# A change to a kernel

A Trainium2 kernel in raw Bass. Each change is traced through the code before it is run; then its result is given, and at the end why.

## The inputs

From the reference program:

~~~python
D_MODEL = 1024
BATCH = 1
SEQ = 256
DEPTH = 2
GRID_W = 64
CTX_LEN = 256
N_DIFF_HEADS = 6
DIFF_HEAD_DIM = 64
DIFF_V_DIM = 2 * DIFF_HEAD_DIM
N_FOURIER_GROUPS = 4
FOURIER_GROUP_DIM = 64
ATTN_QK_W = N_DIFF_HEADS * 2 * DIFF_HEAD_DIM
ATTN_V_W = N_DIFF_HEADS * DIFF_V_DIM
FOURIER_W = N_FOURIER_GROUPS * FOURIER_GROUP_DIM
EVEN_IN_W = 2 * ATTN_QK_W + ATTN_V_W + FOURIER_W
EVEN_MIX_W = ATTN_V_W + FOURIER_W
CONV_K = 3
N_EXPERTS = 16
EC_CAPACITY_FACTOR = 2
D_EXPERT = 1024
ROPE_BASE = 10000.0
Q_BLOCK = 128
EPS = 1e-6
N_EVEN = (DEPTH + 1) // 2
N_ODD = DEPTH // 2
DEPTH_2 = 1
N_MEM = 256
MIX_WIDTH = D_MODEL
M_HEADS = 4
M_WIDTH = MIX_WIDTH // 2
M_DV = M_WIDTH // M_HEADS
M_DK = M_DV // 2
CONV_K_2 = 4
CHUNK = 64
F_BIAS_LO = 3.0
F_BIAS_HI = 6.0
A_HEADS = 4
A_DV = 128
A_WIDTH = A_HEADS * A_DV
Q_LORA = 256
KV_LORA = 128
NOPE_DIM = 128
ROPE_DIM = 64
A_QK = NOPE_DIM + ROPE_DIM
ROPE_THETA = 10000.0
IN_COLS = sum(IN_SPLITS)
X_HEADS = 4
X_HD = 128
def setup_inputs(seed=0):
    out = dict(first_inputs(seed))
    for name, value in second_inputs(seed + 1).items():
        if name != "x":
            out[name + "_2"] = value
    return out
def setup_inputs(seed=0):
    import zlib
    import numpy as np
    out = dict(_drawn_inputs(seed))
    spreads = {}
    factors = {'norm_mix': 3.496,
     'norm_ffn': 4.217,
     'attn_q_norm': 8.0,
     'attn_k_norm': 8.0,
     'lam_k1': 4.058,
     'lam_q2': 4.459,
     'lam_k2': 6.682,
     'attn_subln': 5.81,
     'norm_mix_g_2': 2.934,
     'conv_b_2': 5.713,
     'b_igate_2': 197.112,
     'm_out_g_2': 29.011,
     'cq_norm_g_2': 7.738,
     'ckv_norm_g_2': 4.293,
     'qk_norm_q_2': 6.693,
     'qk_norm_k_2': 7.789,
     'a_out_g_2': 18.761,
     'norm_x_g_2': 8.0,
     'norm_mem_g_2': 8.0,
     'xq_norm_g_2': 8.0,
     'xk_norm_g_2': 8.0,
     'norm_ffn_g_2': 13.04}
    for name, (base, spread) in spreads.items():
        noise = np.random.default_rng([zlib.crc32(name.encode()), seed]).standard_normal(out[name].shape)
        drawn = base * np.exp(spread * noise) if base else spread * noise
        out[name] = __import__('jax').numpy.asarray(drawn.astype(out[name].dtype))
    for name, factor in factors.items():
        out[name] = (out[name] * factor).astype(out[name].dtype)
    return out
~~~

## The kernel

This version passes the check below. Parts that the changes do not touch are left out, as marked.

~~~python
from contextlib import ExitStack
import numpy as np
import concourse.bass as bass
from concourse import mybir
ALU = mybir.AluOpType
ACT = mybir.ActivationFunctionType
AX = mybir.AxisListType.X
F32 = mybir.dt.float32
F32R = mybir.dt.float32r
I32 = mybir.dt.int32
P = 128
D = 1024
SEQ = 256
TT = SEQ // P
KD = D // P
EPS = 1e-6
NEXP = 16
CAP = 2 * SEQ // NEXP
# ... lines 19 to 22 left out
LAM_INIT = 0.8 - 0.6
PI = float(np.pi)
TABLE = {}
# ... lines 26 to 32 stand in the diff
ROWS = {}
_at = 0
for _name, _n in (("norm_mix", 16), ("norm_ffn", 16), ("norm_mix_g_2", 8), ("norm_x_g_2", 8),
# ... lines 36 to 42 left out
def constant_table():
    t = np.zeros((P, TABLE_COLS), np.float32)
    def put(name, a):
        at, n = TABLE[name]
        t[:, at:at + n] = np.asarray(a, np.float64).reshape(-1, n)
    p = np.arange(P)
    put("ident", np.eye(P))
    put("rank", np.tile(np.arange(1, CAP + 1), (P, 1)))
    tok = p[:, None] + P * np.arange(TT)[None, :]
    inv = (np.float32(10000.0) ** (-np.arange(16, dtype=np.float32) / np.float32(16))).astype(np.float32)
    ar = (tok // 64).astype(np.float32)[..., None] * inv
    ac = (tok % 64).astype(np.float32)[..., None] * inv
    put("cos", np.cos(np.concatenate([ar, ar, ac, ac], -1).astype(np.float64)).reshape(P, 128))
    put("sin", np.sin(np.concatenate([-ar, ar, -ac, ac], -1).astype(np.float64)).reshape(P, 128))
    ang = 2 * np.pi * ((tok[..., None] * np.arange(SEQ)) % SEQ) / SEQ
    put("dft_cos", np.cos(ang).reshape(P, 512) / 128.0)
    put("dft_sin", np.sin(ang).reshape(P, 512) / 128.0)
    same = (p[:, None] // 64) == (p[None, :] // 64)
    ang = 2 * np.pi * ((p[:, None] % 64) * (p[None, :] % 64) % 64) / 64
    put("grp_cos", np.where(same, np.cos(ang), 0.0))
# ... lines 63 to 68 stand in the diff
    pick = np.zeros((P, 4, P))
    for h in range(4):
        pick[h, h] = 1.0
    put("pick", pick.reshape(P, 512))
    pick = np.zeros((P, 4, P))
    for j in range(4):
        pick[32 * j, j] = 1.0
    put("pick_ada", pick.reshape(P, 512))
    return t
class Signal:
    def __init__(self, sem):
        self.sem, self.given, self.taken = sem, 0, {}
    def give(self, ins):
        self.given += 1
        ins.then_inc(self.sem, 1)
        return self.given
    def take(self, eng, n=1):
        self.taken[eng.engine] = self.taken.get(eng.engine, 0) + n
        eng.wait_ge(self.sem, self.taken[eng.engine])
# ... lines 88 to 93 left out
def weight_units(w):
    units = []
    def rows(name, a, first, n):
# ... lines 97 to 104 left out
    def ada(l, ch):
        rows(f"ada{l}.{ch}", w["ada_w"][l][:, ch * D:(ch + 1) * D], 0, 4)
    for ch in (0, 1):
# ... lines 108 to 111 left out
    for ch in range(2, 6):
# ... lines 113 to 117 left out
    for ch in range(6):
# ... lines 119 to 142 left out
def build(nc, w, out):
    ctx = ExitStack()
    with ctx:
        def sb(name, shape, dt=F32):
            return ctx.enter_context(nc.sbuf_tensor(name, shape, dt))
        def sem(name):
            return ctx.enter_context(nc.semaphore(name))
        with nc.sbuf_tensor("ring_split", [P, SLOTS, UNIT], F32R) as ring_split:
            pass
        ring = sb("ring", [P, SLOTS, UNIT])
        table = sb("table", [P, TABLE_COLS])
        x = sb("x", [P, TT, D])
        xn = sb("xn", [P, TT, D])
        hT = sb("hT", [P, KD, SEQ])
        vec = sb("vec", [P, NROWS])
        cond = sb("cond", [P, KD, 32])
        ada_row = sb("ada_row", [P, 6, 256])
# ... lines 160 to 168 stand in the diff
        with nc.sbuf_tensor("scratch_split", [P, 13824], F32R) as scratch_split:
            pass
        scratch = sb("scratch", [P, 13824])
        def carve(base, kb, *shape, parts=P):
            n = int(np.prod(shape))
            at = int(kb * 256)
            v = base[0:parts, at:at + n]
            if len(shape) == 1:
                return v
            names = "abcd"[:len(shape)]
            return v.rearrange(f"p ({' '.join(names)}) -> p {' '.join(names)}",
                               **{c: s for c, s in zip(names, shape)})
        S = scratch[:, :]
        XN = xn[:, :, :].rearrange("p t d -> p (t d)")
        HT = hT[:, :, :].rearrange("p k s -> p (k s)")
        TB = table[:, :]
        GT = gate[:, :]
        def tab(name, *shape):
            at, n = TABLE[name]
            v = table[:, at:at + n]
            if not shape:
                return v
            names = "abcd"[:len(shape)]
            return v.rearrange(f"p ({' '.join(names)}) -> p {' '.join(names)}",
                               **{c: s for c, s in zip(names, shape)})
        ident = tab("ident")
        vec_rows, cond_rows = carve(S, 8, P), carve(S, 9, P, parts=16)
        cos1, sin1 = tab("cos", TT, 64), tab("sin", TT, 64)
        dft_cos, dft_sin = tab("dft_cos", TT, SEQ), tab("dft_sin", TT, SEQ)
        mask_q, mask_k = tab("mask_q", TT, SEQ), tab("mask_k", TT, SEQ)
        zeros = mask_k[:, 0, P:SEQ]
        pick, pick_ada = tab("pick", 4, P), tab("pick_ada", 4, P)
        st_at = [0]
        def stat(n):
# ... lines 203 to 205 left out
            return st[:, a:a + n]
        def vcol(name, k=0, n=1):
            at = ROWS[name][0] + k
            return vec[:, at:at + n]
# ... lines 210 to 215 stand in the diff
        f0 = carve(S, 30, TT, 256)
        k0T, q0T = carve(S, 32, HD, 512), carve(S, 44, HD, SEQ)
        spec, w0T = carve(S, 50, 2, 2, SEQ), carve(S, 6, 2, 4, P)
# ... lines 219 to 222 left out
        take_p, take_w = carve(S, 16, TT, NEXP, CAP), carve(S, 20, TT, NEXP, CAP)
        xs = carve(S, 24, KD, CAP)
        w_rep = carve(S, 25, TT, 4, CAP)
        silu_s, act_s = carve(S, 26, 256), carve(S, 27, 256)
        actT = carve(S, 28, 2, P)
        comb = carve(S, 29, SEQ)
        y_s = carve(S, 30, D)
        aff = carve(S, 35, TT, NEXP)
        affT = carve(S, 36, 2, SEQ, parts=16)
# ... lines 232 to 237 stand in the diff
        vm, og = carve(S, 9, TT, 4, 129), carve(S, 14, TT, 512)
        cq, ckv = carve(S, 18, TT, 256), carve(S, 20, TT, 128)
        kr = carve(S, 21, TT, 64)
        cqT, ckvT = carve(S, 22, 2, SEQ), carve(S, 24, 1, SEQ)
        qa, kv = carve(S, 25, TT, 768), carve(S, 31, TT, 1024)
        qmT, kmT = carve(S, 39, 4, SEQ, parts=64), carve(S, 43, 4, SEQ, parts=64)
        kaT, qaT = carve(S, 47, 4, SEQ), carve(XN, 0, 4, SEQ)
        qrT, krT = carve(GT, 0, 4, SEQ, parts=64), carve(S, 51, SEQ, parts=64)
        hm, oa = carve(S, 0, TT, 512), carve(S, 4, TT, 512)
        g_rows = carve(TB, TABLE["dft_cos"][0] / 256.0, 4, SEQ, parts=4)
        g_rows2 = carve(S, 24, 4, SEQ, parts=4)
        sq_t = carve(S, 20, 2, 512)
        trig = tab("cos", 2, TT, 32)
        trig_t = tab("sin", 2, TT, 32)
# ... lines 252 to 258 left out
        hid_hi, hid_lo = carve(SR, 24, 2, 2, SEQ), carve(SR, 28, 2, 2, SEQ)
        banks = [ctx.enter_context(nc.psum_tensor(f"bank{b}", [P, 512], F32)) for b in range(8)]
        landed = [sem(f"landed{s}") for s in range(SLOTS)]
# ... lines 262 to 268 stand in the diff
        def sig(name):
            if name not in signals:
                signals[name] = Signal(sem(name))
            return signals[name]
        place, turns, nxt, ada_open = {}, [0] * 8, [0], [True]
        def tile(pe, name, bank=None):
            if bank is None:
                if nxt[0] % 8 == 7 and ada_open[0]:
                    nxt[0] += 1
                bank = nxt[0] % 8
                nxt[0] += 1
            if turns[bank]:
                pe.wait_ge(free[bank], turns[bank])
            turns[bank] += 1
            assert name not in place, name
            place[name] = (bank, turns[bank])
            return banks[bank]
        def done(name, ins):
            ins.then_inc(full[place[name][0]], 1)
        def product(eng, name):
            b, n = place[name]
            eng.wait_ge(full[b], n)
            return banks[b]
        def copied(eng, name):
            b, n = place[name]
            eng.wait_ge(free[b], n)
        def empty(eng, name, ins):
            b, n = place[name]
            ins.then_inc(free[b], 1)
            eng.wait_ge(free[b], n)
# ... lines 299 to 349 left out
        MOE_READ = sem("moe_read")
        gathered, xs_scaled = sem("gathered"), sem("xs_scaled")
        xs_ready, rep_ready = sem("xs_ready"), sem("rep_ready")
        rep_turned, comb_ready = sem("rep_turned"), sem("comb_ready")
        silu_ready, act_ready = sem("silu_ready"), sem("act_ready")
        act_turned, actT_ready = sem("act_turned"), sem("actT_ready")
        y_left, y_right, combined = sem("y_left"), sem("y_right"), sem("combined")
# ... lines 357 to 387 left out
        def pe_ada(pe, l, ch, u):
# ... lines 389 to 393 left out
            for a in range(2):
                k = 2 * u + a
                for j in range(4):
                    mm = nc.tensor.matmul(T[32 * j:32 * j + 32, c0:c0 + 256], cond[:, k, :],
                                          W[:, a, j * 256:j * 256 + 256], start=(k == 0), stop=(k == 7))
            if u == 3 and ch % 2:
                done(name, mm)
                unit_done_with((f"ada{l}.{ch}", u), name)
            else:
                unit_done((f"ada{l}.{ch}", u), mm)
        def pe_ada_cols(pe, l, n):
            for c in ((0,), (1, 2))[n]:
                copied(pe, f"ada{l}.{c}")
            T = tile(pe, f"adaT{l}.{n}")
            for i in range(4):
                ch, b = 3 * n + i // 2, i % 2
# ... lines 410 to 418 stand in the diff
                done(f"gate{l}.{ch}.{n}", mm)
        def pe_attend(pe, name, n_it, keys, score, value, lag=1):
            def scores(i):
                T = tile(pe, f"{name}s{i}")
                mm = score(T, i)
                done(f"{name}s{i}", mm)
            def turn(i):
# ... lines 426 to 428 left out
                for b in range(keys(i)):
                    mm = nc.tensor.transpose(T[:, b * P:(b + 1) * P], e[:, b * P:(b + 1) * P], ident)
                done(f"{name}p{i}", mm)
# ... lines 432 to 447 left out
        def pe_split_unit(pe, p, n):
            sig("w_split").take(pe)
            release[seat[SPLIT_ORDER[p][n]]] = (sig("w_split").sem, sig("w_split").taken[pe.engine])
            return [z[n % 2].rearrange("p (k n) -> p k n", k=KD) for z in w_parts[p]]
        def pe_turned_split(pe, p, n, name, h, bank=None):
# ... lines 453 to 461 left out
            done(name, mm)
            b, c = place[name]
            unit_parts_read[p][n] = (full[b], c)
        def pe_natural_split(pe, p, n, name, h):
            hi, lo = pe_split_unit(pe, p, n)
            T = tile(pe, name)
            for t in range(TT):
                for k in range(KD):
                    for i, (ht, wt) in enumerate(((h[0], hi), (h[0], lo), (h[1], hi))):
                        mm = nc.tensor.matmul(T[:, t * 256:t * 256 + 256], ht[:, k, t * P:(t + 1) * P],
                                              wt[:, k, :], start=(k + i == 0), stop=(k == KD - 1 and i == 2))
            done(name, mm)
            b, c = place[name]
# ... lines 475 to 501 stand in the diff
            sig("take_ready").take(pe)
# ... lines 503 to 508 stand in the diff
                for k in range(KD):
                    for t in range(TT):
                        mm = nc.tensor.matmul(banks[2][:, k * CAP:(k + 1) * CAP], xn[:, t, k * P:(k + 1) * P],
                                              take_p[:, t, e, :], start=(t == 0), stop=(t == 1))
                mm.then_inc(gathered, 1)
                pe.wait_ge(xs_ready, e + (e0 + 1))
                for m in range(2):
                    for k in range(KD):
# ... lines 517 to 524 left out
                        if k % 2:
                            mm.then_inc(MOE_READ, 1)
                pe.wait_ge(rep_ready, e + (e0 + 1))
# ... lines 528 to 531 left out
                pe.wait_ge(act_ready, e + (e0 + 1))
                for b in range(2):
                    mm = nc.tensor.transpose(TR[:, b * P:(b + 1) * P], act_s[:, b * P:(b + 1) * P], ident)
                mm.then_inc(act_turned, 1)
                pe.wait_ge(actT_ready, e + (e0 + 1))
# ... lines 537 to 539 left out
                for n in range(2):
                    for b in range(2):
                        for j in range(4):
                            mm = nc.tensor.matmul(
                                Y[n][32 * j:32 * j + 32, :], actT[:, b, 32 * j:32 * j + 32],
                                ring[:, down[j][0], b * D + n * 512:b * D + (n + 1) * 512],
                                start=(b == 0), stop=(b == 1))
# ... lines 547 to 560 stand in the diff
            pe_turn_rows(pe, name, xn if src is None else src)
        @block.tensor
        def _(pe):
            pe.wait_ge(loads["ident"], 16)
            pe.wait_ge(loads["cond"], 32)
            T = tile(pe, "cond")
            done("cond", nc.tensor.transpose(T[:, 0:16], cond_rows[:, :], ident[0:16, 0:16]))
            copied(pe, "cond")
            for ch in (0, 1):
                for u in range(4):
                    pe_ada(pe, 0, ch, u)
                if ch == 0:
                    pe_turn_rows_after(pe, "nx")
            pe.wait_ge(loads["rows"], 16 * len(ROWS))
# ... lines 575 to 590 left out
            pe.wait_ge(loads["table"], 16)
# ... lines 592 to 716 left out
            for i in range(4):
                t, n = i // 2, i % 2
                T = tile(pe, f"ukv.{i}")
                done(f"ukv.{i}", nc.tensor.matmul(T[:, :], ckvT[:, 0, t * P:(t + 1) * P],
# ... lines 721 to 724 left out
            for i in range(4):
# ... lines 726 to 728 left out
                    mm = nc.tensor.matmul(T[:, 0:384], cqT[:, k, t * P:(t + 1) * P],
                                          W[:, k, n * 384:(n + 1) * 384], start=(k == 0), stop=(k == 1))
                done(f"uq.{i}", mm)
# ... lines 732 to 737 stand in the diff
                    for h in range(2):
                        mm = nc.tensor.matmul(T[0:64, h * SEQ:(h + 1) * SEQ], wqk_m[:, i, 2 * g + h, :],
                                              ucT[:, 2 * g + h, :], start=True, stop=True)
                    done(f"{name}{g}", mm)
# ... lines 742 to 826 left out
            for n, (name, u) in enumerate(FF_ORDER):
                if name == "ff1":
                    pe_turned_split(pe, 1, n, f"ff1.{u}", (h_hi, h_lo), bank=u % 4)
                else:
                    sig("w_split").take(pe)
                    release[seat[(name, u)]] = (sig("w_split").sem, sig("w_split").taken[pe.engine])
# ... lines 833 to 852 left out
        first = stat(4)
# ... lines 854 to 870 left out
        def _(v):
            V = nc.vector
            def step(ins):
                v_step.give(ins)
                v.wait_ge(v_step.sem, v_step.given)
            def give(name, ins):
                sig(name).give(ins)
                v.wait_ge(sig(name).sem, sig(name).given)
            def bc(ap, shape):
                return ap.to_broadcast(shape)
# ... lines 881 to 911 left out
            def head_norm0(src, t, g, rope):
# ... lines 913 to 916 left out
                step(V.tensor_tensor(b3, s3, bc(ss[:, 0:12].unsqueeze(2), [P, 12, 64]), ALU.mult))
                fin = V.tensor_tensor(s3, b3, bc(heads64[:, g:g + 1, :], [P, 12, 64]), ALU.mult)
                if rope:
                    step(fin)
                    step(V.tensor_tensor(a3, s3, bc(cos1[:, t:t + 1, :], [P, 12, 64]), ALU.mult))
                    s5, b5 = (z.rearrange("p (g s d) -> p g s d", s=2, d=16) for z in (src, tmp_b))
                    sn = sin1[:, t, :].rearrange("p (h s d) -> p h s d", s=2, d=16)
                    for s in range(2):
                        for q in range(2):
                            ins = V.tensor_tensor(b5[:, q::2, s, :], s5[:, q::2, 1 - s, :],
                                                  bc(sn[:, q:q + 1, s, :], [P, 12, 16]), ALU.mult)
                    step(ins)
# ... lines 929 to 934 stand in the diff
                empty(v, f"ada{l}.{c}", V.tensor_tensor(row, T[:, :].rearrange("p (a n) -> p a n", a=2), row, ALU.add))
            def ada_cols(l, n):
                T = product(v, f"adaT{l}.{n}")[:, :].rearrange("p (q b j r) -> p q b j r", q=2, b=2, j=4)
# ... lines 938 to 942 left out
                for c, sub in (((0, 0), (1, 1)) if n == 0 and l == 0 else ((0, 2 * n),)):
                    ins = V.scalar_tensor_tensor(out=gain[:, l, sub, :], in0=ada_col[:, 2 * l + c, 2 * n + 1, :],
                                                 scalar=1.0, in1=vcol(("norm_mix", "norm_ffn")[n], 8 * l, 8),
                                                 op0=ALU.add, op1=ALU.mult)
                give("gain_ready", ins)
            def residual(name, n, gated, last, part=None, between=None):
                tmp = carve(S, 42, TT, 256)
                for u in range(n):
                    xs_ = x[:, :, u * 256:(u + 1) * 256]
                    if part is not None:
                        buf, parts = part
# ... lines 954 to 958 left out
                    if gated is not None:
                        for c in gated:
                            copied(v, c)
                        gt = gate[:, u * 256:(u + 1) * 256].unsqueeze(1)
                        if part is not None:
                            empty(v, f"{name}.{u}", V.tensor_tensor(buf, T, buf, ALU.add))
                            step(V.tensor_tensor(tmp, buf, bc(gt, [P, 2, 256]), ALU.mult))
                        else:
                            empty(v, f"{name}.{u}", V.tensor_tensor(tmp, T, bc(gt, [P, 2, 256]), ALU.mult))
                        give(last, V.tensor_tensor(xs_, xs_, tmp, ALU.add))
                    else:
                        ins = V.tensor_tensor(xs_, xs_, T, ALU.add)
                        empty(v, f"{name}.{u}", ins)
                        give(last, V.tensor_copy(st[:, 255:256], ident[:, 0:1]))
                        if between is not None and u == 1:
                            between()
# ... lines 975 to 984 stand in the diff
                give("aff_ready", V.tensor_tensor(aff, lg_n, bc(soft[:, 0:2].unsqueeze(2), [P, 2, 16]), ALU.mult))
                T = product(v, f"affT{l}")
                empty(v, f"affT{l}", V.tensor_copy(affT[:, 0, :], T[0:16, 0:SEQ]))
                for r in range(CAP // 8):
                    step(V.max(best[0:16, :], affT[:, r % 2, :]))
                    step(V.match_replace(affT[:, 1 - r % 2, :], best[0:16, :], affT[:, r % 2, :], -1.0))
                step(V.tensor_scalar(chosen, affT[:, 0, :], 0.0, None, ALU.is_lt))
                step(V.tensor_tensor_scan(affT[:, 1, :], chosen, chosen, 0.0, ALU.add, ALU.bypass))
# ... lines 993 to 1003 stand in the diff
                    if not first:
                        v.wait_ge(MOE_READ, e * 12 + 12 * e0)
                    v.wait_ge(gathered, e + (e0 + 1))
                    V.tensor_tensor(xs, banks[2][:, 0:256].rearrange("p (k c) -> p k c", k=KD),
                                    bc(gain[:, l, 2, :].unsqueeze(2), [P, KD, CAP]), ALU.mult).then_inc(xs_scaled, 1)
                    v.wait_ge(xs_scaled, e + (e0 + 1))
                    V.tensor_tensor(xs, xs, bc(ada_col[:, 2 * l, 2, :].unsqueeze(2), [P, KD, CAP]),
                                    ALU.add).then_inc(xs_ready, 1)
                    if isinstance(e, int):
                        for t in range(TT):
                            ins = V.tensor_tensor(take_w[:, t, :, :], take_p[:, t, :, :],
                                                  bc(aff[:, t, :].unsqueeze(2), [P, NEXP, CAP]), ALU.mult)
                        step(ins)
                    if not first:
                        v.wait_ge(rep_turned, e + e0)
                    for j in range(4):
                        ins = V.tensor_copy(w_rep[:, :, j, :], take_w[:, :, e, :])
# ... lines 1021 to 1027 stand in the diff
                    if not first:
# ... lines 1029 to 1052 stand in the diff
                v.wait_ge(landed[q], 16 * filled)
                sig("w_hi").take(v)
                give("w_split", V.tensor_tensor(lo[n % 2], ring[:, q, :], hi[n % 2], ALU.subtract))
            v.wait_ge(loads["x"], 16)
            norm_rows(x, xn)
            v.wait_ge(loads["ctx"], 16)
            norm_rows(ctx_raw, ctx_n, ss_ctx)
            v.wait_ge(loads["ada"], 192)
            ada(0, 0)
# ... lines 1062 to 1064 left out
            turned("nx", hT, modulation(0, 0), (0, 2))
            turned("nc", hcT, modulation(0, 1), (0, 2))
            for u in range(9):
# ... lines 1068 to 1073 left out
                if u == 2:
                    v.wait_ge(loads["small"], 16 * N_SMALL)
# ... lines 1076 to 1082 left out
                if u == 2:
                    v.wait_ge(loads["table"], 16)
# ... lines 1085 to 1094 left out
            v.wait_ge(loads["ada1"], 192)
# ... lines 1096 to 1177 left out
                ins = V.tensor_scalar(ang[:, t, :], tab("inv_freq"), pos_f[:, t:t + 1], None, ALU.mult)
# ... lines 1179 to 1390 left out
            for b in range(4):
                t, n = b // 2, b % 2
                T = product(v, f"ff2.{b}")
                xs_ = x[:, t, n * 512:(n + 1) * 512]
                give("out_ready", V.tensor_tensor(xs_, xs_, T[:, :], ALU.add))
        @block.scalar
        def _(s):
            A = nc.scalar
            def step(ins):
                s_step.give(ins)
                s.wait_ge(s_step.sem, s_step.given)
# ... lines 1402 to 1404 left out
                sig("squares_ready").give(ins)
                scaled(src, junk, stats)
            def scaled(src, dst, stats):
# ... lines 1408 to 1418 stand in the diff
                scaled(x, xn, ss)
            def roots(stats, n):
                sig("mean_ready").take(s)
                sig("root_ready").give(A.activation(stats[:, 0:n], stats[:, 0:n], ACT.Sqrt))
            def turned(name, dst, mod, tiles, k0=0):
                for b in tiles:
                    T = product(s, f"{name}.{b}")
                    for i in range(2):
# ... lines 1427 to 1429 left out
                        if sh is None:
                            ins = A.activation(dst[:, k, :], src, ACT.Copy, scale=g)
                        else:
                            ins = A.activation(dst[:, k, :], src, ACT.Identity, bias=sh, scale=g)
                    empty(s, f"{name}.{b}", ins)
            def gate_out(l, ch):
                for n in range(2):
                    T = product(s, f"gate{l}.{ch}.{n}")
# ... lines 1438 to 1448 stand in the diff
                    s.wait_ge(MOE_READ, e * 12 + (12 * e0 + 8))
                    if not first:
                        s.wait_ge(act_ready, e + e0)
# ... lines 1452 to 1461 stand in the diff
                if l == 1:
                    s.wait_ge(loads["mem"], 16)
                    s.wait_ge(MOE_READ, 12 * (2 * NEXP - 1) + 2)
                    squares(mem_raw, mem_n, ss_ctx)
            def round_weights(p, n):
# ... lines 1467 to 1470 left out
                sig("w_hi").give(A.copy(w_parts[p][0][n % 2], ring[:, q, :]))
            s.dma_start(cond_rows[0:8, :], w["c"].rearrange("a (k p) -> (a k) p", p=P)).then_inc(loads["cond"], 16)
            s.dma_start(cond_rows[8:16, :], w["c_ctx"].rearrange("(k p) -> k p", p=P)).then_inc(loads["cond"], 16)
            s.dma_start(ident, w["constants"][:, 0:P]).then_inc(loads["ident"], 16)
            s.dma_start(x[:, :, :], w["x"][0].rearrange("(t p) d -> p t d", p=P)).then_inc(loads["x"], 16)
            s.dma_start(ctx_raw, w["ctx"][0].rearrange("(t p) d -> p t d", p=P)).then_inc(loads["ctx"], 16)
# ... lines 1477 to 1487 left out
            s.wait_ge(loads["x"], 16)
            squares(x, xn)
            s.wait_ge(loads["ctx"], 16)
# ... lines 1491 to 1493 left out
            s.dma_start(table[:, rest], w["constants"][:, rest]).then_inc(loads["table"], 16)
# ... lines 1495 to 1527 left out
            for i in range(2 * HD + 1):
# ... lines 1529 to 1537 left out
                if i >= 1:
# ... lines 1539 to 1542 left out
                    empty(s, f"aT{n}", A.copy(w0T[:, n % 2, :, :].rearrange("p b c -> p (b c)"), T[:, :]))
            sig("gain_ready").take(s, 2)
            def part_out(name, u, dst):
                T = product(s, f"{name}.{u}")[:, :].rearrange("p (t n) -> p t n", t=2)
                empty(s, f"{name}.{u}", A.copy(dst[:, :, u * 256:(u + 1) * 256], T))
# ... lines 1548 to 1551 left out
            part_out("out0f", 2, part0)
            part_out("out0f", 3, part0)
            turned("o0T", hT, lambda k: (subln, None), (1,))
# ... lines 1555 to 1561 stand in the diff
                copied(s, f"n1.{half.start // 2}")
                sig("h_hi").give(A.copy(h1_hi[:, half, :], hT[:, half, :]))
            round_weights(0, 1)
            for n, (part, u) in enumerate(CONV_ORDER[:14]):
                if part == "conv_c":
                    T = product(s, f"conv_c.{u}")
                    empty(s, f"conv_c.{u}", A.copy(cgT[:, 2 * u:2 * u + 2, :].rearrange("p k s -> p (k s)"), T[:, :]))
                if part == "conv_b":
                    copied(s, f"conv_b.{u}")
# ... lines 1571 to 1577 stand in the diff
            turned("nm", memT, plain("norm_mem_g_2"), (1, 3))
            for u in range(2):
                T = product(s, f"in2.{u}")[:, :].rearrange("p (k s) -> p k s", k=2)
                empty(s, f"in2.{u}", A.copy(u_pad[:, 2 * u:2 * u + 2, 3:SEQ + 3], T))
# ... lines 1582 to 1585 left out
            step(A.activation(g_rows2[:, 1, :], g_rows2[:, 0, :], ACT.Exp, scale=-1.0))
            sig("softplus_ready").give(A.activation(g_rows2[:, 2, :], g_rows2[:, 1, :], ACT.Ln, bias=1.0))
            def keys_values(u):
                T = product(s, f"kvx.{u}")[:, :].rearrange("p (t n) -> p t n", t=2)
                dst, c = (kx, vx)[u // 2], (u % 2) * 256
                empty(s, f"kvx.{u}", A.copy(dst[:, :, c:c + 256], T))
# ... lines 1592 to 1631 left out
            def attend(name):
                keys, _ = ATT[name]
                for i in range(9):
                    if i < 8:
# ... lines 1636 to 1640 left out
                        ins = A.activation(att_e[:, i % 2, 0:n], src, ACT.Exp, bias=amax[:, i % 2:i % 2 + 1],
                                           scale=SC2[name], accum_out=asum[:, i:i + 1])
# ... lines 1643 to 1673 left out
            for n, (name, u) in enumerate(FF_ORDER):
# ... lines 1675 to 1682 left out
                if name == "ff1":
# ... lines 1684 to 1686 left out
                    sig("hid_hi").give(A.copy(hid_hi[:, u % 2, :, :], hid[:, u % 2, :, :]))
        @block.gpsimd
        def _(g):
            for name, a in ROW_SOURCES(w).items():
                at, n = ROWS[name]
                g.dma_start(vec_rows[at:at + n, :], a).then_inc(loads["rows"], 16)
            g.wait_ge(landed[7], 16)
            small = []
            for i, name in enumerate(("attn_q_norm", "attn_k_norm")):
                small.append((heads64[:, i, :], w[name].to_broadcast([P, 64])))
            for i, name in enumerate(("qk_norm_q_2", "qk_norm_k_2")):
# ... lines 1698 to 1707 stand in the diff
            small.append((pos_i[:, 1:2], w["positions_2"][:, P:SEQ].rearrange("a p -> p a")))
# ... lines 1709 to 1714 stand in the diff
                before = seating(g)[2]
                if AHEAD <= g < SLOTS:
                    sp.wait_ge(landed[g - AHEAD], 16)
                if g >= SLOTS:
                    sp.wait_ge(*release[before])
            sp.wait_ge(loads["cond"], 32)
            sp.wait_ge(loads["ident"], 16)
            for item in units:
                if item in ("moe0", "moe1"):
                    l = int(item[-1])
                    g0, e0 = seat[item], NEXP * l
                    mats = [w[n][l] for n in ("moe_w_gate", "moe_w_up", "moe_w_down")]
                    def load_expert(e, s):
                        rows = mats[s // 4][e, (s % 4) * 256:(s % 4 + 1) * 256, :] if isinstance(e, int) else \
                            mats[s // 4][e][(s % 4) * 256:(s % 4 + 1) * 256, :]
                        q = expert_slot(l, s)[0]
                        sp.dma_start(ring[:, q, :].rearrange("p (a n) -> p a n", a=2),
                                     rows.rearrange("(a p) n -> p a n", p=P)).then_inc(landed[q], 16)
# ... lines 1733 to 1737 left out
                    with sp.Fori(1, NEXP) as e:
                        for s in range(SLOTS):
                            sp.wait_ge(MOE_READ, e * 12 + (12 * (e0 - 1) + s + 1))
# ... lines 1741 to 1743 left out
                    if l == 1:
                        sp.wait_ge(*release[g0 + SLOTS * (NEXP - 1)])
# ... lines 1746 to 1752 left out
                sp.dma_start(ring[:, q, 0:a * b].rearrange("p (a b) -> p a b", a=a),
                             src if len(src.shape) == 3 else src.unsqueeze(1)).then_inc(landed[q], 16)
            sp.wait_ge(sig("out_ready").sem, 4)
            sp.dma_start(out[0].rearrange("(t p) d -> p t d", p=P), x[:, :, :]).then_inc(stored, 16)
            sp.wait_ge(stored, 16)
def _two_pi():
    rest, parts = 2 * np.pi, []
    for bits in (9, 11):
        q = 2.0 ** (np.floor(np.log2(abs(rest))) - bits + 1)
        c = np.floor(rest / q) * q
        parts.append(float(c))
# ... lines 1764 to 1770 stand in the diff
    def rows(a):
        names = "abc"[:len(a.shape) - 1]
        return a.rearrange(f"{' '.join(names)} (k p) -> ({' '.join(names)} k) p", p=P)
    src = {n: rows(w[n]) for n in ROWS if n not in ("q_nope", "k_nope")}
# ... lines 1775 to 1777 left out
_INS = ["x", "c", "ctx", "c_ctx", "ada_w", "ada_b", "norm_mix", "norm_ffn", "attn_w_in", "attn_q_norm",
        "attn_k_norm", "lam_q1", "lam_k1", "lam_q2", "lam_k2", "attn_subln", "attn_w_out", "conv_w_in",
        "conv_w", "conv_w_out", "router_w", "moe_w_gate", "moe_w_up", "moe_w_down", "mem_2", "positions_2",
        "norm_mix_g_2", "w_in_2", "conv_w_2", "conv_b_2", "wq_m_2", "wk_m_2", "b_igate_2", "b_fgate_2",
# ... lines 1782 to 1798 left out
~~~

## The check

Each version is built for the chip and then run in the instruction-level simulator with its race detector on. The run must end, and the outputs must be finite and agree with the reference within bounds. A version can fail by a data race, a semaphore race, a deadlock, NaN or inf, wrong values, a read of memory that it has not written, or a refusal by the build. The simulator fills memory that was never written with NaN and refuses most reads of bytes that still belong to an earlier tile. The race detector takes semaphore waits and drains, with what follows from them, as order. Queue order serves between TensorE's matmuls and transposes, except in the row-tile case below; on another engine it does not order a compute instruction's write after an earlier compute instruction's read, whatever the distance. It also counts as data races, when nothing orders them, two engines on one PSUM bank and 32-partition quadrant, reads included; two matmuls from different row tiles of one tiling mode into one bank and quadrant; and two Pool instructions in which different Q7 cores both read or both write the same 16 partitions, the cores being counted from each operand's start partition. A wait on an engine's compute instruction covers its earlier compute instructions. Most reads of SBUF or PSUM bytes last written under another tensor's name are refused, padding included.

## Change 1, to the kernel above

~~~diff
--- before.py
+++ after.py
@@ -26,7 +26,7 @@
 _at = 0
 for _name, _n in (("ident", 128), ("rank", CAP), ("cos", 128), ("sin", 128),
                   ("dft_cos", 512), ("dft_sin", 512), ("grp_cos", 128), ("grp_nsin", 128),
-                  ("inv_freq", 32), ("mask_q", 512), ("mask_k", 512), ("pick", 512), ("pick_ada", 512)):
+                  ("inv_freq", 32), ("fold", 16), ("mask_q", 512), ("mask_k", 512), ("pick", 512), ("pick_ada", 512)):
     TABLE[_name] = (_at, _n)
     _at += _n
 TABLE_COLS = _at
@@ -63,6 +63,7 @@
     put("grp_nsin", np.where(same, -np.sin(ang), 0.0))
     step = (np.arange(0, 64, 2, dtype=np.float32) / np.float32(64)).astype(np.float32)
     put("inv_freq", np.tile(np.float32(1.0) / (np.float32(10000.0) ** step), (P, 1)))
+    put("fold", np.arange(16)[None, :] == (p % 32)[:, None])
     other = np.arange(SEQ)
     put("mask_q", np.where(other <= tok[..., None], 0.0, MASKED).reshape(P, 512))
     put("mask_k", np.where(tok[..., None] <= other, 0.0, MASKED).reshape(P, 512))
@@ -160,9 +161,8 @@
         ada_col = sb("ada_col", [P, 3, 4, KD])
         gain = sb("gain", [P, 2, 3, KD])
         gate = sb("gate", [P, D])
-        router = sb("router", [P, 2, KD, NEXP])
+        router = sb("router", [P, 2, KD, 32])
         heads64 = sb("heads64", [P, 8, 64])
-        wqk_m = sb("wqk_m", [P, 2, 4, 64])
         gate_bias = sb("gate_bias", [4, 2])
         pos_i = sb("pos_i", [P, TT], I32)
         st = sb("st", [P, 256])
@@ -210,6 +210,7 @@
         ctx_n = carve(S, 0, TT, D)
         ctx_raw = carve(S, 10, TT, D)
         hcT = carve(S, 44, KD, SEQ)
+        wqk_m = ada_row[:, 0:2, :].rearrange("p i (h e) -> p i h e", h=4)
         ada_rows = {0: [ada_row[:, 2 * c:2 * c + 2, :] for c in range(3)],
                     1: [carve(S, kb, 2, 256) for kb in (16, 50, 52)]}
         q0, k0, v0 = carve(S, 0, TT, 768), carve(S, 6, 4, 768), carve(S, 18, 4, 768)
@@ -232,6 +233,7 @@
         chosen, order = carve(S, 38, SEQ, parts=16), carve(S, 39, SEQ, parts=16)
         order_n = carve(S, 40, TT, NEXP)
         lg_n = carve(S, 40.5, TT, NEXP)
+        lg_parts = carve(S, 43, SEQ)
         cgT, cu = carve(S, 0, KD, SEQ), carve(S, 8, KD, SEQ + 2)
         zc, zg = carve(S, 17, KD, SEQ), carve(S, 25, KD, SEQ)
         u_pad, ucT = carve(S, 0, 4, SEQ + 3), carve(S, 5, 4, SEQ)
@@ -262,7 +264,7 @@
         unit_read = sem("unit_read")
         full = [sem(f"full{b}") for b in range(8)]
         free = [sem(f"free{b}") for b in range(8)]
-        loads = {n: sem(f"load_{n}") for n in ("table", "ident", "x", "ctx", "rows", "cond", "ada", "ada1", "small", "mem")}
+        loads = {n: sem(f"load_{n}") for n in ("table", "ident", "x", "ctx", "rows", "cond", "ada", "ada1", "small", "mem", "qk_maps")}
         stored = sem("stored")
         v_step, s_step, p_step = Signal(sem("v_step")), Signal(sem("s_step")), Signal(sem("p_step"))
         signals = {}
@@ -410,9 +412,9 @@
                 mm = nc.tensor.transpose(T[:, i * P:(i + 1) * P],
                                          ada_rows[l][ch // 2][:, ch % 2, b * P:(b + 1) * P], ident)
             done(f"adaT{l}.{n}", mm)
-        def pe_gate(pe, l, ch):
+        def pe_gate(pe, l, ch, at=(None, None)):
             for n in range(2):
-                T = tile(pe, f"gate{l}.{ch}.{n}")
+                T = tile(pe, f"gate{l}.{ch}.{n}", bank=at[n])
                 for j in range(2):
                     mm = nc.tensor.matmul(T[:, j * 256:j * 256 + 256], pick_ada[:, 2 * n + j, :],
                                           ada_rows[l][ch // 2][:, ch % 2, :], start=True, stop=True)
@@ -475,27 +477,30 @@
             unit_parts_read[p][n] = (full[b], c)
         def pe_moe(pe, l):
             pe_turn_rows_after(pe, f"nf{l}")
-            T = tile(pe, f"lgn{l}")
+            T = tile(pe, f"lgp{l}", bank=0)
+            for k in range(KD):
+                if k % 2 == 0:
+                    copied(pe, f"nf{l}.{k // 2}")
+                j = k % 4
+                mm = nc.tensor.matmul(T[32 * j:32 * j + 32, 0:SEQ], router[:, l, k, :], hT[:, k, :],
+                                      start=(k < 4), stop=(k >= 4))
+            done(f"lgp{l}", mm)
+            copied(pe, f"lgp{l}")
+            T = tile(pe, f"lgn{l}", bank=1)
             for t in range(TT):
-                for k in range(KD):
-                    if t == 0 and k % 2 == 0:
-                        copied(pe, f"nf{l}.{k // 2}")
-                    mm = nc.tensor.matmul(T[:, t * NEXP:(t + 1) * NEXP], hT[:, k, t * P:(t + 1) * P],
-                                          router[:, l, k, :], start=(k == 0), stop=(k == KD - 1))
+                mm = nc.tensor.matmul(T[:, t * NEXP:(t + 1) * NEXP], lg_parts[:, t * P:(t + 1) * P], tab("fold"),
+                                      start=True, stop=True)
             done(f"lgn{l}", mm)
             sig("aff_ready").take(pe)
-            T = tile(pe, f"affT{l}")
+            T = tile(pe, f"affT{l}", bank=0)
             for t in range(TT):
                 mm = nc.tensor.transpose(T[0:16, t * P:(t + 1) * P], aff[:, t, :], ident)
             done(f"affT{l}", mm)
-            pe_gate(pe, l, 5)
+            pe_gate(pe, l, 5, (2, 3))
             for b in range(4):
-                T = tile(pe, f"moe_acc{l}.{b}", bank=4 + b)
-                mm = nc.tensor.matmul(T[:, :], zeros[:, :], table[:, 0:512], start=True, stop=False,
-                                      skip_group_check=True)
-                done(f"moe_acc{l}.{b}", mm)
+                tile(pe, f"moe_acc{l}.{b}", bank=4 + b)
             sig("order_ready").take(pe)
-            T = tile(pe, f"ord{l}", bank=0)
+            T = tile(pe, f"ord{l}", bank=1)
             for t in range(TT):
                 mm = nc.tensor.transpose(T[:, t * 16:t * 16 + 16], order[:, t * P:(t + 1) * P], ident[0:16, 0:16])
             done(f"ord{l}", mm)
@@ -503,6 +508,7 @@
             for b in range(4):
                 if turns[b]:
                     pe.wait_ge(free[b], turns[b])
+                product(pe, f"moe_acc{l}.{b}")
             e0 = NEXP * l
             GU, TR, Y = banks[0], banks[1], banks[2:4]
             with pe.Fori(0, NEXP) as e:
@@ -547,14 +553,12 @@
                             if n == 1 and b == 1:
                                 mm.then_inc(MOE_READ, 1)
                 pe.wait_ge(comb_ready, e + (e0 + 1))
-                pe.wait_ge(y_left, e + (e0 + 1))
-                pe.wait_ge(y_right, e + (e0 + 1))
-                for t in range(TT):
-                    for n in range(2):
-                        mm = nc.tensor.matmul(banks[4 + 2 * t + n][:, :], comb[:, t * P:(t + 1) * P],
-                                              y_s[:, n * 512:(n + 1) * 512], start=False, stop=False,
-                                              skip_group_check=True)
-                mm.then_inc(combined, 1)
+                for n in range(2):
+                    pe.wait_ge((y_left, y_right)[n], e + (e0 + 1))
+                    for t in range(TT):
+                        nc.tensor.matmul(banks[4 + 2 * n + t][:, :], comb[:, t * P:(t + 1) * P],
+                                         y_s[:, n * 512:(n + 1) * 512], start=False, stop=False,
+                                         skip_group_check=True).then_inc(combined, 1)
         def pe_turn_rows_after(pe, name, src=None):
             sig("xn_ready").take(pe)
             sig("xn2_ready").take(pe)
@@ -732,6 +736,7 @@
             unit_done_with(("uq", 0), "uq.3")
             for k in range(4):
                 sig("uc_ready").take(pe)
+            pe.wait_ge(loads["qk_maps"], 32)
             for i, name in enumerate(("qm", "km")):
                 for g in range(2):
                     T = tile(pe, f"{name}{g}")
@@ -929,6 +934,7 @@
                     fin = V.tensor_tensor(s3, a3, b3, ALU.add)
                 give("rope_ready", fin)
             give("cond_clear", V.memset(cond[:, :, :], 0.0))
+            give("router_clear", V.memset(router[:, :, :, :], 0.0))
             def ada(l, c):
                 T = product(v, f"ada{l}.{c}")
                 row = ada_rows[l][c]
@@ -975,10 +981,11 @@
             def moe(l):
                 norm_rows(x, xn, ss, 4)
                 turned(f"nf{l}", hT, modulation(l, 2), (0, 2))
+                T = product(v, f"lgp{l}")
+                empty(v, f"lgp{l}", V.tensor_copy(lg_parts, T[:, 0:SEQ]))
                 T = product(v, f"lgn{l}")[:, 0:32].rearrange("p (t e) -> p t e", t=2)
                 step(V.tensor_reduce(soft[:, 0:2], T, AX, ALU.max))
                 empty(v, f"lgn{l}", V.tensor_tensor(lg_n, T, bc(soft[:, 0:2].unsqueeze(2), [P, 2, 16]), ALU.subtract))
-                sig("router_in").give(V.tensor_copy(st[:, 254:255], ident[:, 0:1]))
                 sig("router_exp").take(v)
                 step(V.tensor_reduce(soft[:, 2:4], lg_n, AX, ALU.add))
                 step(V.reciprocal(soft[:, 0:2], soft[:, 2:4]))
@@ -993,11 +1000,18 @@
                 give("order_ready", V.tensor_tensor(order, affT[:, 1, :], chosen, ALU.mult))
                 T = product(v, f"ord{l}")
                 empty(v, f"ord{l}", V.tensor_copy(order_n, T[:, 0:32].rearrange("p (t e) -> p t e", t=2)))
-                rank = bc(tab("rank").unsqueeze(1), [P, NEXP, CAP])
-                for t in range(TT):
-                    ins = V.tensor_tensor(take_p[:, t, :, :], bc(order_n[:, t, :].unsqueeze(2), [P, NEXP, CAP]),
-                                          rank, ALU.is_equal)
-                give("take_ready", ins)
+                def take(e, n):
+                    rank = bc(tab("rank").unsqueeze(1), [P, n, CAP])
+                    for t in range(TT):
+                        ins = V.tensor_tensor(take_p[:, t, e:e + n, :],
+                                              bc(order_n[:, t, e:e + n].unsqueeze(2), [P, n, CAP]), rank, ALU.is_equal)
+                        if t == 0:
+                            step(ins)
+                    return ins
+                give("take_ready", take(0, 2))
+                step(take(2, NEXP - 2))
+                for n in range(2):
+                    copied(v, f"gate{l}.5.{n}")
                 e0 = NEXP * l
                 def expert(e):
                     first = isinstance(e, int) and l == 0
@@ -1021,7 +1035,7 @@
                     ins.then_inc(rep_ready, 1)
                     v.wait_ge(rep_turned, e + (e0 + 1))
                     if not first:
-                        v.wait_ge(combined, e + e0)
+                        v.wait_ge(combined, e * 4 + 4 * e0)
                     V.tensor_copy(comb, banks[1][:, 256:512]).then_inc(comb_ready, 1)
                     v.wait_ge(silu_ready, e + (e0 + 1))
                     v.wait_ge(MOE_READ, e * 12 + (12 * e0 + 8))
@@ -1029,24 +1043,22 @@
                         v.wait_ge(act_turned, e + e0)
                     V.tensor_tensor(act_s, banks[0][:, 256:512], silu_s, ALU.mult).then_inc(act_ready, 1)
                     v.wait_ge(MOE_READ, e * 12 + (12 * e0 + 12))
-                    V.tensor_copy(y_s[:, 512:1024], banks[3][:, :]).then_inc(y_right, 1)
+                    V.tensor_tensor(y_s[:, 0:512], banks[2][:, :], gate[:, 0:512], ALU.mult).then_inc(y_left, 1)
+                    V.tensor_tensor(y_s[:, 512:1024], banks[3][:, :], gate[:, 512:1024], ALU.mult).then_inc(y_right, 1)
                 expert(0)
                 with v.Fori(1, NEXP) as e:
                     expert(e)
                 if l == 1:
                     v.wait_ge(loads["mem"], 16)
                     norm_rows(mem_raw, mem_n, ss_ctx)
-                for n in range(2):
-                    copied(v, f"gate{l}.5.{n}")
-                v.wait_ge(combined, e0 + NEXP)
-                tmp = carve(S, 42, 2, 512)
                 for b in range(4):
-                    t, n = b // 2, b % 2
-                    T = banks[4 + b]
-                    empty(v, f"moe_acc{l}.{b}", V.tensor_tensor(tmp[:, b % 2, :], T[:, :],
-                                                                gate[:, n * 512:(n + 1) * 512], ALU.mult))
+                    n, t = b // 2, b % 2
+                    v.wait_ge(combined, 4 * (e0 + NEXP - 1) + b + 1)
                     xs_ = x[:, t, n * 512:(n + 1) * 512]
-                    give("x_ready", V.tensor_tensor(xs_, xs_, tmp[:, b % 2, :], ALU.add))
+                    ins = V.tensor_tensor(xs_, xs_, banks[4 + b][:, :], ALU.add)
+                    ins.then_inc(free[place[f"moe_acc{l}.{b}"][0]], 1)
+                for b in range(4):
+                    copied(v, f"moe_acc{l}.{b}")
             def rest_of_weights(p, n):
                 q, filled, _ = seating(seat[SPLIT_ORDER[p][n]])
                 hi, lo = w_parts[p]
@@ -1408,11 +1420,17 @@
                 roots(stats, 2)
                 sig("scale_ready").take(s)
                 sig("xn2_ready").give(A.activation(dst[:, 1, :], src[:, 1, :], ACT.Copy, scale=stats[:, 1:2]))
-            def squares_of_x(parts):
+            def load_table(func):
+                A.activation(st[:, 250:251], ident[:, 0:1], func)
+            def squares_of_x(parts, updated=None):
+                load_table(ACT.Sqrt)
                 for i in range(4):
-                    sig("x_ready").take(s)
+                    if updated:
+                        copied(s, f"{updated}.{i}")
+                    else:
+                        sig("x_ready").take(s)
                     n = D // parts
-                    for t, c in ([(0, i), (1, i)] if parts == 4 else [(i // 2, i % 2)]):
+                    for t, c in ([(0, i), (1, i)] if parts == 4 else [(i % 2, i // 2)]):
                         ins = A.activation(xn[:, t, c * n:(c + 1) * n], x[:, t, c * n:(c + 1) * n], ACT.Square,
                                            accum_out=pieces[:, t, c:c + 1])
                 sig("squares_ready").give(ins)
@@ -1438,11 +1456,16 @@
                     empty(s, f"gate{l}.{ch}.{n}", A.copy(gate[:, n * 512:(n + 1) * 512], T[:, :]))
             def moe(l):
                 squares_of_x(4)
+                load_table(ACT.Exp)
                 turned(f"nf{l}", hT, modulation(l, 2), (1, 3))
-                sig("router_in").take(s)
+                for b in range(4):
+                    bank, n = place[f"moe_acc{l}.{b}"]
+                    s.wait_ge(free[bank], n - 1)
+                    A.activation(banks[bank][:, :], table[:, 0:512], ACT.Copy, scale=0.0).then_inc(full[bank], 1)
                 copied(s, f"lgn{l}")
                 sig("router_exp").give(A.activation(lg_n, lg_n, ACT.Exp))
                 gate_out(l, 5)
+                load_table(ACT.Silu)
                 e0 = NEXP * l
                 def expert(e):
                     first = isinstance(e, int) and l == 0
@@ -1452,10 +1475,6 @@
                     A.activation(silu_s, banks[0][:, 0:256], ACT.Silu).then_inc(silu_ready, 1)
                     s.wait_ge(act_turned, e + (e0 + 1))
                     A.copy(actT.rearrange("p b c -> p (b c)"), banks[1][:, 0:256]).then_inc(actT_ready, 1)
-                    s.wait_ge(MOE_READ, e * 12 + (12 * e0 + 12))
-                    if not first:
-                        s.wait_ge(combined, e + e0)
-                    A.copy(y_s[:, 0:512], banks[2][:, :]).then_inc(y_left, 1)
                 expert(0)
                 with s.Fori(1, NEXP) as e:
                     expert(e)
@@ -1555,7 +1574,7 @@
             moe(0)
             s.wait_ge(MOE_READ, 12 * NEXP)
             round_weights(0, 0)
-            squares_of_x(2)
+            squares_of_x(2, "moe_acc0")
             gate_out(1, 2)
             for half in (slice(0, 4), slice(4, 8)):
                 turned("n1", hT, modulation(1, 0), (half.start // 2 + 1,))
@@ -1571,7 +1590,7 @@
                     sig("zg_hi").give(A.copy(zg_hi[:, 2 * u:2 * u + 2, :], zg[:, 2 * u:2 * u + 2, :]))
                 round_weights(0, n + 2)
             moe(1)
-            squares_of_x(2)
+            squares_of_x(2, "moe_acc1")
             sig("angle_ready").take(s)
             sig("trig_ready").give(A.activation(trig, trig, ACT.Sin))
             turned("n2", hT, plain("norm_mix_g_2"), (1, 3))
@@ -1698,10 +1717,9 @@
                 small.append((heads64[:, 2 + i, :], w[name][:, P:192].to_broadcast([P, 64])))
             for i, name in enumerate(("lam_q1", "lam_k1", "lam_q2", "lam_k2")):
                 small.append((heads64[:, 4 + i, :], w[name].to_broadcast([P, 64])))
+            sig("router_clear").take(g)
             for l in range(2):
-                small.append((router[:, l, :, :], w["router_w"][l].rearrange("(k p) e -> p k e", p=P)))
-            for i, name in enumerate(("wq_m_2", "wk_m_2")):
-                small.append((wqk_m[:, i, :, :], w[name][0].rearrange("h d e -> d h e")))
+                small.append((router[:, l, :, 0:NEXP], w["router_w"][l].rearrange("(k p) e -> p k e", p=P)))
             small.append((gate_bias[:, 0:1], w["b_igate_2"].rearrange("a h -> h a")))
             small.append((gate_bias[:, 1:2], w["b_fgate_2"].rearrange("a h -> h a")))
             small.append((pos_i[:, 0:1], w["positions_2"][:, 0:P].rearrange("a p -> p a")))
@@ -1709,6 +1727,10 @@
             assert len(small) == N_SMALL
             for dst, src in small:
                 g.dma_start(dst, src, allow_slow_non_contiguous=True).then_inc(loads["small"], 16)
+            product(g, "adaT0.0")
+            for i, name in enumerate(("wq_m_2", "wk_m_2")):
+                g.dma_start(wqk_m[:, i, :, :], w[name][0].rearrange("h d e -> d h e"),
+                            allow_slow_non_contiguous=True).then_inc(loads["qk_maps"], 16)
         @block.sync
         def _(sp):
             def room(g):
@@ -1764,7 +1786,7 @@
         rest -= c
     return parts + [float(np.float32(rest))]
 TWO_PI = _two_pi()
-N_SMALL = 16
+N_SMALL = 14
 AHEAD = 3
 TAIL = 8
 def ROW_SOURCES(w):
~~~

### Trace

1. The hunks in order:
   - Table gains `fold` (16 columns). `router` rows widen from 16 to 32. `wqk_m` becomes a view of `ada_row[:, 0:2]`. `lg_parts` is at scratch 43 to 44 KiB.
   - Semaphore `qk_maps`; `pe_gate` takes banks.
   - Router logits go into four quadrants of bank 0, then are folded in bank 1. `affT` uses bank 0, gates 2 and 3, `ord` bank 1. `moe_acc` loses its PE zeroing.
   - Combine counts four per expert, with bank `4 + 2n + t`.
   - Vector: router clear, fold copy, split `take_p`, gated `y_s`, additions to `x` straight from PSUM.
   - Scalar: `load_table`, `squares_of_x(updated)`, PSUM seeds, no `y_s` copy.
   - Pool: router after the clear, query/key maps later. `N_SMALL` 14.

2. Table and space. `fold` is (128, 16) and matches its 16 columns. `dft_cos` lies before it, so `g_rows` keeps its base. `router` grows from 1024 to 2048 B, `wqk_m` gives back 2048 B, and the table adds 64 B: a net decrease.

3. Small loads. 2 head norms, 2 `qk_norm`, 4 lambdas, 2 router, 2 bias and 2 positions make 14. The maps add 2 × 16 = 32 to `qk_maps`, which `pe.wait_ge(loads["qk_maps"], 32)` demands in full.

4. Does the map DMA overwrite `ada_row[:, 0:2]` too early? Those are chunks 0 and 1 of layer 0. `adaT0.0` transposes `ch = 3*0 + i//2`, so 0 and 1. Gates read chunks 2 and 5, `adaT0.1` reads 3 and 4, and layer 1 keeps its rows in scratch. Vector's addition into the row precedes the PE through `copied(pe, "ada0.0")`. `product(g, "adaT0.0")` waits for the last reader. The view is [128, 2, 4, 64] and matches `d h e`.

5. Router padding. `give("router_clear", V.memset(...))` is taken by Pool before the DMAs write columns 0 to 15, so columns 16 to 31 are written zeros. The PE's read comes behind Vector's `loads["small"]` wait, reached through the later Vector signals.

6. Folded logits. For k = 0..3, j = 0..3 with `start`; for k = 4..7 the same quadrants with `stop`. Does one start clear another quadrant's sum? The Trainium skill's page on PSUM says the zero region is the bank times the quadrants written, and each matmul writes one. These are column tiles with K = 128, not row tiles. `copied(pe, nf.{k//2})` covers each new pair of `hT` columns.
   Vector copies all 128 partitions, then `lg_parts.T @ fold` sums p, p+32, p+64, p+96. The `lg_parts` bytes overlap `residual`'s `tmp`, whose last read is closed by `give(last, ...)`.

7. Removed `router_in`. Scalar's Exp on `lg_n` now waits `copied(s, lgn)`. That increment sits on the subtract that writes `lg_n`, so the order holds.

8. Seeds. `place[...]` gives (bank, n), and Scalar waits `free[bank] >= n - 1`, then writes zeros and increments `full[bank]`. Could a previous `nf` tile hold that bank? If so it is turn n-1; Scalar emptied tiles 1 and 3 itself, and Vector empties 0 and 2 without needing the seeds. The PE waits `product(pe, moe_acc)` before any combine. Increments of `full` by PE and Scalar alternate through `free`, so neither can meet the other's wait.

9. Are the bits right with `start=False` everywhere? The skill's PSUM page says a ScalarE write leaves the bits alone and that only a zero seed is safe either way. A set bit adds to 0; a clear bit overwrites on expert 0 and adds from expert 1. Each combine matmul covers 128 × 512. Source columns 0 to 511 are identity, ranks, cos, sin and part of `dft_cos`, all loaded and finite; `scale=0.0` yields zeros. The writer of `trig` for the second layer is left out in part; before `moe(1)`, Scalar's `scale_ready` orders it, after `moe(1)`, Vector's `combined` wait does.

10. `take_p`. `take_ready` now covers experts 0 and 1 only. Can the PE reach expert 2 unordered? At e = 0 it waits `xs_ready`, which Vector issues after `step(take(2, 14))`. Before that it reads only expert 0, whose columns are disjoint from 2 to 15.

11. Expert loop, l = 0. e = 0: `MOE_READ` reaches 12 after the four n = 1 increments; Vector multiplies banks 2 and 3 by `gate` into `y_s`. Then y_left and y_right reach 1 and combine reaches 4. e = 1: Vector waits `combined >= 4` before `comb` and `y_s` are rewritten. e = 15: it waits 60. For l = 1, e = 0 it waits 64, the total of layer 0. The next gather into bank 2 follows both y waits.
    `gate` is written before: `copied(v, gate{l}.5.n)` stands ahead of `expert(0)`.

12. Scalar's lost waits on `MOE_READ` +12 and `combined`. `silu_s` is still guarded by the previous `act_ready`. `actT` is guarded by this expert's `act_turned`, a PE instruction after the previous down matmuls. Bank 1 on Scalar follows Vector's `comb` copy through `act_ready`, `act_turned`.
    After the loop, layer 0 keeps `s.wait_ge(MOE_READ, 12 * NEXP)`. Layer 1 starts `mem_n` after +2 and the last `act_turned`; its place is left out, so no overlap is shown.

13. End of layer. Vector waits 4·(e0+15)+b+1, so 61 to 64, or 125 to 128. Matmul b writes bank 4+2n+t = 4+b, with n = b//2 and t = b%2, and the addition uses those halves of `x`. TensorE matmuls complete in program order by the skill's TensorE page, so each count names its bank.
    Scalar waits `copied(moe_acc.i)` and squares tile i%2, half i//2: the same piece. Its write to `xn` follows the last gather. All four `x_ready` gives at the end of the layer lost their four takes. `gate_out(1, 2)` comes after these waits, hence after Vector's last read of `gate`.

14. `load_table` rewrites `st[:, 250:251]`. Between Sqrt and Exp lie `mean_ready` and `scale_ready`; between Exp and Silu lie the waits in `empty`. So rewrites are ordered. How far `stat` allocates is left out; nothing printed reaches 250.

15. Deadlock. Scalar's seeds need only Vector's and its own frees; PE's `ord` needs `order_ready`, and Vector's gate wait needs PE gates issued before it. No cycle appears.

16. No fault found. The riskiest new access is the ScalarE seed of banks 4 to 7 under never-started accumulation. It is closed by `s.wait_ge(free[bank], n - 1)` and `product(pe, f"moe_acc{l}.{b}")`, with zero valid for either bit. Residual doubt lies in column 250 and the hidden place of `mem_n`. The version is expected to pass.

Verdict before the run: it passes the check (chance of passing: 80 in 100).

### Result

The version passed the check. It also gave the right result on a Trainium2 chip.

## Why change 1 passed

A near version failed with a data race:

~~~text
RaceCondition: Single-core race (core 0)
READ(scratch) without proper synchronization with prior op WRITE(scratch) which is DVE instruction #534, but this READ is only synchronized with DVE instructions through #533.
Prior Instruction I-5590 : DVE TensorTensor wait:S[free1]>=23 out=[dt.float32@scratch_set+4096:[[13824, 128], [1, 64]]] in=[dt.float32@scratch_set+10240:[[13824, 128], [1, 2], [0, 32]], dt.float32@table_set+128:[[3792, 128], [0, 2], [1, 32]]] op=AluOpType.is_equal  update:S[v_step]++1
[cut]
~~~

From that version to this one:

~~~diff
--- before.py
+++ after.py
@@ -1010,5 +1010,5 @@
                     return ins
                 give("take_ready", take(0, 2))
-                give("take_ready", take(2, NEXP - 2))
+                step(take(2, NEXP - 2))
                 for n in range(2):
                     copied(v, f"gate{l}.5.{n}")
~~~

The easiest place to break was the split write of `take_p`. `Signal.take` counts `n` more per call on an engine, here one. PE's `sig("take_ready").take(pe)` runs once per `pe_moe`, so it waits for 1 in layer 0 and 2 in layer 1. The passing version gives `take_ready` once per layer, after `take(0, 2)`. The remainder uses `step(take(2, NEXP - 2))`, which counts on `v_step`.

In the near version that remainder was a second `give("take_ready", ...)`. Layer 0 then left the count at 2, so PE's layer 1 wait was already met. The unordered write matches: scratch element 4096 is `take_p` at 16 KiB, the run of 64 is 2 experts × 32, t = 0, `is_equal` against the rank columns, updating `v_step`.

#533 is likely the `order_n` copy, whose `free` count PE still awaits in `for b in range(4)`. The reader is likely the layer 1 gather matmul; the message does not name it. The rule for `take_ready`, one give per take, comes from the code. The remaining columns are ordered by `xs_ready`, which Vector issues after that `step`.

The trace in hindsight. The forecast was right. Step 10 came nearest: it shows that experts 2 to 15 are ordered through `xs_ready`. It did not count gives against takes of `take_ready` over both layers: 1 and 1 per layer here, 2 and 1 in the near version. Recounted and holding: 14 small loads, 32 on `qk_maps`, waits of 4, 60 and 64, and the final 61 to 64 and 125 to 128.

Steps 9, 12 and 14 rested partly on left-out lines: the `trig` writer, the place of `mem_n`, and the extent of `stat`. The pass settles these for the simulator, and the correct chip result was also reported.

To carry over. When a produced tile is split into parts and a counting signal is reused in a later layer, count gives against takes per layer: an extra give can satisfy the next layer's wait before its data is written.
